# A change to a kernel

A Trainium2 kernel in raw Bass. Each change is traced through the code before it is run; then its result is given, and at the end why.

## The inputs

From the reference program:

~~~python
D_MODEL = 1024
BATCH = 1
SEQ = 256
DEPTH = 1
PLE_DIM = 256
D_FF = 2816
FFN_RES_WEIGHT = 0.5
NORM_EPS = 1e-6
Q_BLOCK = 128
MLA_HEADS = 8
MLA_NOPE = 64
MLA_ROPE = 32
MLA_QK = MLA_NOPE + MLA_ROPE
MLA_V = 64
Q_LORA = 384
KV_LORA = 256
ROPE_BASE = 10000.0
SB_HEADS = 8
SB_HEAD_DIM = 64
SB_WIDTH = SB_HEADS * SB_HEAD_DIM
MLA_WIDTH = MLA_HEADS * MLA_V
COL_CQ = Q_LORA
COL_CKV = KV_LORA
COL_KROPE = MLA_ROPE
COL_SB = 3 * SB_WIDTH
COL_GATES = 2 * D_MODEL
IN_COLS = COL_CQ + COL_CKV + COL_KROPE + COL_SB + COL_GATES
SPLITS = list(np.cumsum([COL_CQ, COL_CKV, COL_KROPE, COL_SB])[:])
DEPTH_2 = 2
N_A_LAYERS = DEPTH_2 // 2
N_B_LAYERS = DEPTH_2 - N_A_LAYERS
N_HEADS = 16
HEAD_DIM = 64
N_KV_GROUPS = 4
HEADS_PER_GROUP = N_HEADS // N_KV_GROUPS
D_FF_2 = 4 * D_MODEL
CONV_WIDTH = 3
CMP_BLOCK = 32
CMP_STRIDE = 16
SEL_BLOCK = 64
SEL_TOP_N = 16
WINDOW = 512
PHI_HIDDEN = 256
N_BUCKETS = 32
MAX_DISTANCE = 128
EPS = 1e-6
NEG_INF = -1e30
FORCED_SCORE = 1e9
def setup_inputs(seed=0):
    out = dict(first_inputs(seed))
    for name, value in second_inputs(seed + 1).items():
        if name != "x":
            out[name + "_2"] = value
    return out
def setup_inputs(seed=0):
    import zlib
    import numpy as np
    out = dict(_drawn_inputs(seed))
    spreads = {}
    factors = {'ffn1_norm': 5.319,
     'mix_norm': 4.787,
     'q_latent_norm': 8.0,
     'kv_latent_norm': 8.0,
     'q_head_norm': 8.0,
     'k_head_norm': 8.0,
     'ffn2_norm': 16.116,
     'ple_norm': 200.0,
     'kv_norm_2': 10.466,
     'cmp_pe_k_2': 200.0,
     'cmp_pe_v_2': 155.781,
     'rel_bias_2': 9.742,
     'norm_mix_2': 3.404,
     'norm_mlp_2': 8.0,
     'p': 5.334,
     'w_ple_gate': 7.445,
     'w_ple_proj': 5.198}
    for name, (base, spread) in spreads.items():
        noise = np.random.default_rng([zlib.crc32(name.encode()), seed]).standard_normal(out[name].shape)
        drawn = base * np.exp(spread * noise) if base else spread * noise
        out[name] = __import__('jax').numpy.asarray(drawn.astype(out[name].dtype))
    for name, factor in factors.items():
        out[name] = (out[name] * factor).astype(out[name].dtype)
    return out
~~~

## The kernel

This version passes the check below. Parts that the changes do not touch are left out, as marked.

~~~python
from contextlib import ExitStack
import numpy as np
import concourse.bass as bass
from concourse import mybir
F32 = mybir.dt.float32
F32R = mybir.dt.float32r
BF16 = mybir.dt.bfloat16
I32 = mybir.dt.int32
ALU = mybir.AluOpType
ACT = mybir.ActivationFunctionType
AX = mybir.AxisListType
P = 128
S = 256
# ... lines 14 to 21 left out
HEADS, NOPE, ROPE = 8, 64, 32
QK = NOPE + ROPE
NCMP = S // 16 - 1
NVALID0 = 7
G_HEADS = 16
PAIRS = G_HEADS // 2
# ... lines 28 to 30 left out
_sizes = [("ffn1", FF + FF // 2), ("latent", 3), ("sb_q", 2), ("sb_k", 2), ("sb_v", 2), ("q_up", 2),
          ("kv_up", 1), ("gates", 8), ("branch", 4), ("w_out", 4), ("ffn2", FF + FF // 2),
          ("ple_gate0", 1), ("ple_proj", 1), ("ple_gate", 3), ("conv_in", 12), ("conv_out", 4), ("mlp0", 2 * MF),
          ("kv_raw", 2), ("k_att", 2), ("nsa_q0", 1), ("nsa_gate", 1), ("nsa_q1", 1), ("phi_k", 2),
          ("nsa_q2", 1), ("phi_v", 2), ("nsa_q3", 1), ("v_att", 2), ("nsa_out", 4), ("mlp1", 2 * MF)]
C, _at = {}, 0
for _name, _n in _sizes:
    C[_name] = _at
# ... lines 39 to 41 left out
NSA_Q = [C[f"nsa_q{j}"] for j in range(4)]
PHI = [C["phi_k"], C["phi_k"] + 1, C["phi_v"], C["phi_v"] + 1]
# ... lines 44 to 46 left out
_pieces = [("ffn1", 4), ("mix", 8), ("c_q", 2), ("c_kv", 1), ("o", 4), ("merged", 4), ("ffn2", 4), ("p", 1),
           ("ple", 8), ("mix0", 4), ("conv", 4), ("mlp0", 4), ("kv", 8), ("mix1", 4), ("blk_k", 1),
           ("blk_v", 1), ("o_nsa", 4), ("mlp1", 4)]
# ... lines 50 to 91 left out
class Steps:
    def __init__(self, eng, sem):
        self.eng, self.sem, self.n = eng, sem, 0
    def inc(self, ins):
        ins.then_inc(self.sem, 1)
        self.n = self.n + 1
    def wait(self):
        self.eng.wait_ge(self.sem, self.n)
    def done(self, ins):
        self.inc(ins)
        self.wait()
def program(nc, x_t, p_t, positions, weights, small, consts, rel_bias, bias_rows, bias_skew, out):
    with ExitStack() as ctx:
        def sb(name, shape, dt=F32):
            return ctx.enter_context(nc.sbuf_tensor(name, shape, dt))
        def sem(name):
            return ctx.enter_context(nc.semaphore(name))
# ... lines 109 to 119 left out
        heads = sb("heads", [P, 16, S])
        f_at = nc.sbuf_base
        x_f, y_f = sb("x_f", [P, KT, S]), sb("y_f", [P, KT, S])
        blk_k = nc.alloc_sbuf_tensor_at("blk_k", [P, 16, 2, 64], F32R, offset=f_at)
        y_hl = sb("y_hl", [P, KT, 2, S], F32R)
        hidden = nc.alloc_sbuf_tensor_at("hidden", [P, 2 * MF, 2, S], F32R, offset=over)
        second = sb("second", [P, 2, 2, S])
        x_h, x_l = x_hl[:, :, 0, :], x_hl[:, :, 1, :]
        y_h, y_l = y_hl[:, :, 0, :], y_hl[:, :, 1, :]
        blk_v = nc.alloc_sbuf_tensor_at("blk_v", [P, 16, 2, 64], F32R, offset=nc.sbuf_base)
# ... lines 130 to 133 left out
        r_lat = sb("r_lat", [P, 2, S])
# ... lines 135 to 147 left out
        raw_landed = [sem(f"raw_landed{i}") for i in range(RING)]
        hi_split, lo_split, chunk_used = sem("hi_split"), sem("lo_split"), sem("chunk_used")
        first_hi, first_lo = sem("first_hi"), sem("first_lo")
        x_in, small_in, con_in, relb_in, pos_in, p_in = (
            sem("x_in"), sem("small_in"), sem("con_in"), sem("relb_in"), sem("pos_in"), sem("p_in"))
        setup = sem("setup")
        sq_ready, ss_ready, ms_ready, r0_ready = sem("sq_ready"), sem("ss_ready"), sem("ms_ready"), sem("r0_ready")
        op_hi, op_lo = sem("op_hi"), sem("op_lo")
        second_out, sig_in = sem("second_out"), sem("sig_in")
        ffn_sig, hid_full, hid_hi, hid_lo = sem("ffn_sig"), sem("hid_full"), sem("hid_hi"), sem("hid_lo")
        acc_ready, h_upd, drained = sem("acc_ready"), sem("h_upd"), sem("drained")
        dve_step, act_step = sem("dve_step"), sem("act_step")
        ab_ready, sum_ready, r_ready, rt_mm, conv_full = (
            sem("ab_ready"), sem("sum_ready"), sem("r_ready"), sem("rt_mm"), sem("conv_full"))
        rope_ang, rope_sin = sem("rope_ang"), sem("rope_sin")
        sv_done, qk_raw, ss_head = sem("sv_done"), sem("qk_raw"), sem("ss_head")
        rq_mm, rq_done = sem("rq_mm"), sem("rq_done")
        r_head, bc_ready, normed, k_raw, kr_ready, kr_done = (
            sem("r_head"), sem("bc_ready"), sem("normed"), sem("k_raw"), sem("kr_ready"), sem("kr_done"))
        m_scores, m_max, m_exp, m_prob, m_pt, m_ptc, m_pv = (
            sem("m_scores"), sem("m_max"), sem("m_exp"), sem("m_prob"), sem("m_pt"), sem("m_ptc"), sem("m_pv"))
        s_z, s_abs, s_min, s_ln, s_l, s_e, s_x, s_a, s_pv = (
            sem("s_z"), sem("s_abs"), sem("s_min"), sem("s_ln"), sem("s_l"), sem("s_e"), sem("s_x"), sem("s_a"),
            sem("s_pv"))
        merged_done = sem("merged_done")
        ple_sig = sem("ple_sig")
        bias_ready, bias_out, bias_in = sem("bias_ready"), sem("bias_out"), sem("bias_in")
        bias_mm = sem("bias_mm")
        gates_done, ple_raw, g_raw = sem("gates_done"), sem("ple_raw"), sem("g_raw")
        kv_done, blk_ready = sem("kv_done"), sem("blk_ready")
        phi_t = sem("phi_t")
# ... lines 179 to 184 stand in the diff
            sem("c_scores"), sem("c_sub"), sem("c_exp"), sem("c_prob"), sem("c_pt"), sem("c_ptc"))
        n_scores, n_max, n_exp, n_pt, n_ptc, n_ptd, n_pv = (
            sem("n_scores"), sem("n_max"), sem("n_exp"), sem("n_pt"), sem("n_ptc"), sem("n_ptd"),
            sem("n_pv"))
        y_ready, stored = sem("y_ready"), sem("stored")
        def col(name, i=0, n=1):
            return par[:, SM[name] + i:SM[name] + i + n]
# ... lines 192 to 195 left out
        x_flat, sq_flat, y_flat = flat(x_f), flat(sq), flat(y_f)
        x_hlf = x_hl[:, :, :, :].rearrange("p a b c -> p (a b c)")
        x_hf, x_lf = x_hlf[:, 0:KT * S], x_hlf[:, KT * S:2 * KT * S]
        by_l = lambda ap: ap.rearrange("p (l n) -> p l n", l=16)
        phi_second, phi_sum = second[0:60, 0, :, :], second[0:60, 1, :, :]
        two = lambda ap: ap.rearrange("p (a b) -> p a b", a=2)
        r_two = r_sb[:, :].rearrange("p (a b) -> p a b", a=1).to_broadcast([P, 2, S])
# ... lines 203 to 218 left out
        c_p = y_flat[:, 0:1024].rearrange("p (q t g n) -> p q t g n", q=2, t=4, g=4)
        c_t = y_flat[:, 1024:2048]
        c_n = (NVALID0, NCMP)
        k_rs, kr_cos, kr_sin = t_ab[:, 0, :], hid_f[64:128, 0, :], hid_f[64:128, 1, :]
        q_mult, lat_sq = second[:, 0, 0, :], second[:, 0, 1, :]
# ... lines 224 to 227 left out
        lat_raw = heads[:, 0:5, :]
        n_q, n_ks, n_kw, n_vs, n_vw = heads[:, 0:8, :], heads[:, 8:10, :], heads[:, 10:12, :], heads[:, 12:14, :], heads[:, 14:16, :]
# ... lines 230 to 232 left out
        def n_parts(k):
            t, e = k // 2, k % 2
            far, own = n_far[t % 3][:, 512 * e:512 * e + 512], n_own[t % 3][:, 256 * e:256 * e + 256]
            return far[:, 0:256], far[:, 256:512], own[:, 0:128], own[:, 128:256]
        def n_scaled(eng, t, q):
            ap, n = (n_own[t % 3], 128) if q == 0 else (n_far[t % 3], 256)
            ap = ap.rearrange("p (e b n) -> p e b n", e=2, b=2)
# ... lines 240 to 246 stand in the diff
        def _(sp):
            sp.dma_start(h[:, :, :], x_t).then_inc(x_in, 16)
            sp.dma_start(par[:, :], small).then_inc(small_in, 16)
            for c in range(RING):
                sp.dma_start(raw[:, c, :], weights[c]).then_inc(raw_landed[c], 16)
            sp.dma_start(con[:, :], consts).then_inc(con_in, 16)
            sp.dma_start(relb[0:32, :], rel_bias).then_inc(relb_in, 16)
# ... lines 254 to 263 left out
        def _(pool):
# ... lines 265 to 289 left out
            pool.dma_start(heads[:, 0:2, :], p_t).then_inc(p_in, 16)
            pool.wait_ge(p_in, 16)
            low("ffn2")
            low("mlp0")
            pool.wait_ge(chunk_used, C["mlp0"] + 2 * MF)
            toeplitz = bass.AP(tensor=bias_skew, offset=P - 1, ap=[[LINE, P], [P * SKEW, G_HEADS], [1, S]])
            pool.dma_start(gate_or_bias[:, :, :], toeplitz).then_inc(bias_in, 16)
            pool.wait_ge(bias_in, 16)
            pool.wait_ge(op_lo, PC["mix1"] + 1)
            nc.gpsimd.memset(blk_k[:, :, :, 60:64].bitcast(F32), 0.0).then_inc(setup, 1)
# ... lines 300 to 306 stand in the diff
            low("mlp1")
        @block.scalar
        def _(act):
            st = Steps(act, act_step)
            def split(c, s, turn):
                act.wait_ge(raw_landed[s], 16 * turn)
                dst, src = w_hi[:, s, :], raw[:, s, :]
                if c is not None and c == C["nsa_gate"]:
                    dst, src = gate_parts(s)[0], gate_parts(s)[2]
                nc.scalar.activation(dst, src, ACT.Copy).then_inc(hi_split, 1)
            def nxt(c):
                if c + RING < N_CHUNKS:
                    act.wait_ge(chunk_used, c + 1)
                    split(c + RING, c % RING, (c + RING) // RING + 1)
# ... lines 321 to 327 left out
            def hi(dst, src, full_sem=None, full_value=None, free=None):
                if full_sem is not None:
                    act.wait_ge(full_sem, full_value)
                if free is not None:
                    act.wait_ge(chunk_used, free)
                nc.scalar.activation(dst, src, ACT.Copy).then_inc(op_hi, 1)
            def gained_hi(dst, src, name, a, b):
                for t in range(a, b):
                    ins = nc.scalar.activation(dst[:, t - a, :], src[:, t - a, :], ACT.Copy, scale=col(name, t))
                ins.then_inc(op_hi, 1)
            def rsqrt(name, rows=slice(0, P), load=True):
                if load:
                    nc.scalar.preload_act_table_set("natural_log_exp_and_others")
                act.wait_ge(ms_ready, NO[name] + 1)
                st.done(nc.scalar.activation(t_a[rows, :], t_m[rows, :], ACT.Ln))
                nc.scalar.activation(t_exp[rows, :], t_a[rows, :], ACT.Exp, scale=-0.5).then_inc(r0_ready, 1)
# ... lines 344 to 365 left out
            def second_half(stage, n, dst, src):
                nc.scalar.activation(dst, src, ACT.Copy).then_inc(second_out, 1)
            def ups(stage):
                c0, b, e0 = C[stage], HID[stage], 0 if stage == "ffn1" else FF
                for j in range(UPS[stage]):
# ... lines 371 to 376 left out
                    if stage in ("ffn1", "ffn2"):
# ... lines 378 to 382 left out
                        nc.scalar.activation(hidden[:, j, 0, :], hid_f[:, 0, :], ACT.Copy).then_inc(hid_hi, 1)
                    else:
                        act.wait_ge(hid_full, b + j + 1)
                        nc.scalar.activation(hidden[:, 2 * j:2 * j + 2, 0, :], hid_f[:, :, :],
                                             ACT.Copy).then_inc(hid_hi, 1)
# ... lines 388 to 412 left out
            for q in range(4):
                a = slice(512 * q, 512 * q + 512)
                nc.scalar.activation(w_hi[:, 0, a], raw[:, 0, a], ACT.Copy).then_inc(first_hi if q < 3 else hi_split, 1)
# ... lines 416 to 428 left out
            nc.scalar.activation(sq[:, 0:3, :], lat_raw[:, 0:3, :], ACT.Square).then_inc(sq_ready, 1)
            nc.scalar.activation(sq[:, 3:5, :], lat_raw[:, 3:5, :], ACT.Square).then_inc(sq_ready, 1)
            nc.scalar.activation(x_f[64:96, 4, :], k_rs[64:96, :], ACT.Square,
                                 scale=float(QK) ** -0.5).then_inc(sq_ready, 1)
            for j in range(4):
                nxt(C["sb_q"] + j)
            rsqrt("c_q")
# ... lines 436 to 447 stand in the diff
                    hd = 4 * j + 2 * t
                    nc.scalar.activation(sq[:, hd:hd + 2, :], two(bank[:, 2 - 2 * j + t, :]),
                                         ACT.Square).then_inc(sq_ready, 1)
                nxt(C["q_up"] + j)
# ... lines 452 to 458 stand in the diff
            def m_front(hd):
                act.wait_ge(m_max, hd + 1)
                for q in range(2):
                    c = slice(0, 128) if q == 0 else slice(128, 384)
                    o = 4 * (hd % 2) + q
                    nc.scalar.activation(m_p[hd % 2][:, c], m_p[hd % 2][:, c], ACT.Exp, scale=q_scale[:, q, hd:hd + 1],
                                         bias=stat[:, 8 + o:9 + o], accum_out=stat[:, 16 + o:17 + o]).then_inc(m_exp, 1)
            for hd in range(HEADS + 1):
# ... lines 467 to 475 left out
                if hd >= 1:
# ... lines 477 to 481 left out
                    nc.scalar.activation(m_t[(hd - 1) % 2], bank[:, 2, 0:384], ACT.Copy).then_inc(m_ptc, 1)
                if hd in gate_ends:
                    nxt(C["gates"] + gate_ends[hd])
                if hd >= 2 and hd % 2 == 0:
                    t = hd // 2 - 1
                    act.wait_ge(m_pv, 2 * hd)
                    hi(y_h[:, t:8:4, :], two(bank[:, 4 + t % 2, :]), s_pv, hd)
# ... lines 489 to 493 left out
            for half in range(2):
                nxt(C["branch"] + 2 * half)
                for j in range(2 * half, 2 * half + 2):
                    hi(x_h[:, 2 * j:2 * j + 2, :], x_f[:, 2 * j:2 * j + 2, :], merged_done, j + 1)
# ... lines 498 to 500 left out
            hi(x_h[:, 0:2, :], heads[:, 0:2, :], p_in, 16)
# ... lines 502 to 517 left out
            def conv_turn(i):
# ... lines 519 to 522 left out
                nc.scalar.activation(y_h[:, bass.ds(i * 2, 2), :], y_f[:, bass.ds(i * 2, 2), :], ACT.Copy).then_inc(op_hi, 1)
# ... lines 524 to 530 left out
            norm("mlp0", x_h, w, (w, w + 1, w + 2), w + 3)
            ups("mlp0")
            downs("mlp0", "kv", x_h)
            c = C["kv_raw"]
            nxt(c)
            for j in range(4):
                gained_hi(y_h[:, 2 * j:2 * j + 2, :], h[:, 2 * j:2 * j + 2, :], "mix1", 2 * j, 2 * j + 2)
# ... lines 538 to 554 stand in the diff
                act.wait_ge(phi_full, w + 1)
# ... lines 556 to 563 stand in the diff
            nc.scalar.preload_act_table_set("natural_log_exp_and_others")
            nxt(PHI[3])
            def n_exps(k):
                act.wait_ge(n_max, k + 1)
                ns = n_stat[k // 2 % 3]
                for m, ap in enumerate(n_parts(k)):
                    q, e, b = 1 - m // 2, k % 2, m % 2
                    nc.scalar.activation(ap, ap, ACT.Exp, scale=-1.0, bias=ns[:, 1, q, e, b:b + 1],
                                         accum_out=ns[:, 2, q, e, b:b + 1]).then_inc(n_exp, 1)
            def n_copies(t):
# ... lines 574 to 576 left out
                nc.scalar.activation(nsa_t[:, t % 2, 0, 0:512], bank[:, 5, :], ACT.Copy).then_inc(n_ptc, 1)
                if t % 2 == 0:
                    act.wait_ge(n_pt, 2 * t + 2)
                    nc.scalar.activation(nsa_t[:, t % 2, :, 512:768], two(bank[:, 7, :]), ACT.Copy).then_inc(n_ptx, 1)
            def v_in(w):
                act.wait_ge(chunk_used, C["v_att"] + w + 1)
                for t in range(2):
                    nc.scalar.activation((n_vs, n_vw)[w][:, t, :], bank[:, 6 + w, t * 256:t * 256 + 256], ACT.Copy,
                                         scale=r_tok[:, 0, t:t + 1]).then_inc(v_done, 1)
            nxt(NSA_Q[3])
# ... lines 587 to 598 left out
            for t in range(2, PAIRS + 2):
                if t < PAIRS:
                    n_exps(2 * t)
                n_copies(t - 2)
                if t < PAIRS:
                    n_exps(2 * t + 1)
                if t == 2:
                    act.wait_ge(c_pt, 1)
                    nc.scalar.activation(c_t[:, 512:1024], bank[:, 1, :], ACT.Copy).then_inc(c_ptc, 1)
                if t in (5, 7, 9):
                    m = (t - 5) // 2
                    hi(y_h[:, 2 * m:2 * m + 2, :], two(bank[:, m % 2, :]), n_pv, 2 * m + 2)
            hi(y_h[:, 6:8, :], two(bank[:, 1, :]), n_pv, PAIRS)
# ... lines 612 to 616 left out
        def _(dve):
# ... lines 618 to 622 left out
            def nxt(c):
                if c + RING == C["nsa_gate"]:
                    g_hi, g_lo, g_raw_ = gate_parts(c % RING)
                    dve.wait_ge(hi_split, c + RING + 1)
                    V.tensor_tensor(g_lo, g_raw_, g_hi.bitcast(F32), ALU.subtract).then_inc(lo_split, 1)
                elif c + RING < N_CHUNKS:
                    split(c % RING, c + RING + 1)
# ... lines 630 to 635 left out
            def lo(dst, src, hi_part):
                made[0] += 1
                dve.wait_ge(op_hi, made[0])
                V.tensor_tensor(dst, src, hi_part.bitcast(F32), ALU.subtract).then_inc(op_lo, 1)
# ... lines 640 to 759 left out
                st.done(V.tensor_scalar(tab, tab, cst("shift", 1), None, ALU.add))
                V.tensor_scalar(tab, tab, pi, -pi, ALU.min, ALU.max).then_inc(rope_ang, 1)
            def rope_tables():
                dve.wait_ge(rope_sin, 1)
                st.done(V.tensor_scalar(rope_keys, rope_keys, cst("sign", 1), None, ALU.mult))
                dve.wait_ge(setup, 5)
                V.tensor_copy(rope_query[64:96, :], rope_keys[64:96, :])
# ... lines 767 to 775 stand in the diff
                                               in1=rope_keys[0:64, :], op0=ALU.mult, op1=ALU.mult))
                V.tensor_tensor(kr_cos, kr_cos, kr_sin, ALU.add).then_inc(kr_ready, 1)
            dve.wait_ge(small_in, 16)
            dve.wait_ge(x_in, 16)
            for j in range(4):
                operand_piece("ffn1", x_h, x_l, j)
            for q in range(4):
# ... lines 783 to 815 left out
            V.tensor_tensor(sq[:, 3, :], sq[:, 3, :], sq[:, 4, :], ALU.add).then_inc(sum_ready, 1)
            for j in range(4):
                c = C["sb_q"] + j
                dve.wait_ge(chunk_used, c + 1)
                b = two(bank[:, TURN + (DRAIN["sb"] + j) % 3, :])
                V.scalar_tensor_tensor(out=y_f[:, 2 * j:2 * j + 2, :], in0=b, scalar=0.125 if j < 2 else 1.0,
                                       in1=r_two, op0=ALU.mult, op1=ALU.mult).then_inc(drained, 1)
# ... lines 823 to 837 stand in the diff
                for t in range(2):
                    hd = 4 * j + 2 * t
                    dve.wait_ge(sq_ready, SQ["head"] + 2 * j + t + 2)
                    V.tensor_tensor(heads[:, hd:hd + 2, :], two(bank[:, 2 - 2 * j + t, :]),
                                    q_mult.rearrange("p (a b) -> p a b", a=1).to_broadcast([P, 2, S]),
                                    ALU.mult).then_inc(qk_raw, 1)
                nxt(C["q_up"] + j)
            dve.wait_ge(ss_ready, NO["head"] + 1)
            st.done(V.tensor_tensor(t_a[:, :], bank[:, SUMS, 0:S], lat_sq, ALU.mult))
            V.scalar_tensor_tensor(out=t_m[:, :], in0=t_a[:, :], scalar=EPS, in1=bank[:, SUMS, S:2 * S], op0=ALU.add,
                                   op1=ALU.add).then_inc(ms_ready, 1)
            def keys_in(t):
                b = two(bank[:, 4 + t, :])
                dve.wait_ge(sq_ready, SQ["head"] + t + 6)
                for e in range(2):
                    k = heads[0:NOPE, 8 + 4 * t + e:8 + 4 * t + e + 3:2, :]
                    rows = slice(64 * e, 64 * e + 64)
                    lat = r_lat[rows, 1:2, :].to_broadcast([64, 2, S])
                    V.scalar_tensor_tensor(out=k, in0=b[rows], scalar=col("k_head")[rows], in1=lat, op0=ALU.mult,
                                           op1=ALU.mult).then_inc(qk_raw, 1)
            def normed_keys(p):
                dve.wait_ge(bc_ready, p // 2 + 1)
                y = heads[:, 8 + 2 * p:10 + 2 * p, :]
                V.tensor_tensor(y, y, two(bank[:, key_bank[p], :]), ALU.mult).then_inc(normed, 1)
            keys_in(0)
            newton("head", t_b[:, :], r_head)
            keys_in(1)
            dve.wait_ge(rq_mm, 1)
            r_q = bank[:, 0, 0:S].rearrange("p (t g i) -> p t i g", t=2, g=4)[:, :, 0:4, 0:2]
            for dst, factor_of_q in ((q_scale, float(QK) ** -0.5), (q_minus, -float(QK) ** -0.5)):
                V.tensor_scalar(dst.rearrange("p t (i g) -> p t i g", g=2), r_q, factor_of_q, None,
                                ALU.mult).then_inc(rq_done, 1)
            dve.wait_ge(kr_done, 1)
            for p in range(2):
                normed_keys(p)
            dve.wait_ge(chunk_used, C["kv_up"] + 1)
            for t in range(2):
                V.tensor_scalar(mv[:, t, :], bank[:, 2 + t, :], r_tok[:, 1, t:t + 1], None, ALU.mult).then_inc(qk_raw, 1)
            for p in range(2, 4):
                normed_keys(p)
            def gates_in(j):
                dve.wait_ge(chunk_used, C["gates"] + j + 1)
# ... lines 880 to 887 stand in the diff
                if hd < HEADS:
                    dve.wait_ge(s_z, hd + 1)
                    dve.wait_ge(s_abs, hd + 1)
                    V.tensor_scalar(s_m, bank[:, z_bank[hd % 2], 0:384], -1.0, 0.0, ALU.mult, ALU.min).then_inc(s_min, 1)
                    dve.wait_ge(m_scores, hd + 1)
                    mp = m_p[hd % 2]
                    if hd >= 2:
# ... lines 895 to 908 left out
                if hd < HEADS:
# ... lines 910 to 914 left out
                    lm = s_lm.rearrange("p (a b) -> p a b", a=3)[:, 0:3:2, :]
                    one = con[:, CN["tri"]:CN["tri"] + P].rearrange("p (a b) -> p a b", a=1).to_broadcast([P, 2, P])
                    st.done(V.tensor_tensor(s_m.rearrange("p (a b) -> p a b", a=3)[:, 0:3:2, :], lm, one, ALU.mult))
                    V.tensor_tensor(lm, lm, s_m.rearrange("p (a b) -> p a b", a=3)[:, 0:3:2, :],
                                    ALU.subtract).then_inc(s_l, 1)
                    dve.wait_ge(m_exp, 2 * hd + 2)
                    st.done(V.reciprocal(stat[:, 24 + o:26 + o], stat[:, 16 + o:18 + o]))
# ... lines 922 to 927 stand in the diff
                    t = hd // 2 - 1
                    lo(y_l[:, t:8:4, :], two(bank[:, 4 + t % 2, :]), y_h[:, t:8:4, :])
            gates_in(7)
            dve.wait_ge(gates_done, 4)
            mla = (hid_f, sq[:, 2:4, :])
            for half in range(2):
                c = C["branch"] + 2 * half
# ... lines 935 to 949 left out
                for j in range(2 * half, 2 * half + 2):
                    lo(x_l[:, 2 * j:2 * j + 2, :], x_f[:, 2 * j:2 * j + 2, :], x_h[:, 2 * j:2 * j + 2, :])
# ... lines 952 to 954 left out
            lo(x_l[:, 0:2, :], heads[:, 0:2, :], x_h[:, 0:2, :])
# ... lines 956 to 1027 left out
            def blocks(w, halves):
                dve.wait_ge(kv_done, w + 1)
                pe = col("pe_k" if w == 0 else "pe_v", 0, 16)
                for half in halves:
                    for e in range(2):
                        rows = slice(64 * half, 64 * half + 64)
                        src = kv_f[w][64 * e:64 * e + 64, :, :].rearrange("p a (n l) -> p l a n", l=16)
                        dst = y_flat[rows, 960 * w:960 * w + 960].rearrange("p (l g n) -> p l g n", l=16, g=4)
                        V.tensor_tensor(dst[:, :, e:4:2, :], src[:, :, :, half:half + NCMP],
                                        pe[rows, :].rearrange("p (l a n) -> p l a n", a=1, n=1).to_broadcast(
                                            [64, 16, 2, NCMP]), ALU.add).then_inc(blk_ready, 1)
            def keys_in(w):
                dve.wait_ge(chunk_used, C["k_att"] + w + 1)
                V.tensor_tensor((n_ks, n_kw)[w], two(bank[:, (6, 0)[w], :]), r_two, ALU.mult).then_inc(kv_done, 1)
            for w in range(2):
                raw_in(w)
# ... lines 1044 to 1072 stand in the diff
            V.memset(mv[:, 1, 0:64], 0.0)
            def phi_silu(w):
                dve.wait_ge(phi_low, w + 1)
                V.tensor_tensor(phi_sum[:, w, :], bank[0:60, PHI_BANK[w], 0:256], phi_second[:, w, :],
                                ALU.add).then_inc(phi_full, 1)
                dve.wait_ge(phi_full, w + 1)
# ... lines 1079 to 1085 stand in the diff
            phi_silu(1)
            nxt(PHI[3])
            dve.wait_ge(bias_in, 16)
            def n_tops(k):
                t, e, ns = k // 2, k % 2, n_stat[k // 2 % 3]
                bias = gate_or_bias[:, NSA_ORDER[k], :]
                dve.wait_ge(n_scores, k + 1)
# ... lines 1093 to 1102 left out
            def n_factors(t):
# ... lines 1104 to 1109 left out
                V.tensor_tensor(ns[:, 3], ns[:, 3], g, ALU.mult).then_inc(n_fac, 1)
# ... lines 1111 to 1123 left out
            for e in range(2):
                rows = slice(64 * e, 64 * e + 64)
                src = bank[rows, 0, 256:288].rearrange("p (a b) -> p a b", a=2)
                ins = V.tensor_copy(k_cmp[rows, :, e, 0:NCMP], src[:, :, 0:NCMP])
            ins.then_inc(cmp_done, 1)
            for g in range(4):
                rows = slice(32 * g, 32 * g + NCMP)
                ins = V.tensor_copy(v_cmp[rows, :], bank[rows, 0, 320:384])
            ins.then_inc(cmp_done, 1)
            nxt(NSA_Q[3])
# ... lines 1134 to 1138 left out
            for q in range(2):
# ... lines 1140 to 1145 left out
                mx = c_max[:, q, :].rearrange("p (t g n) -> p t g n", t=4, n=1).to_broadcast([P, 4, 4, c_n[q]])
# ... lines 1147 to 1154 left out
            for q in range(2):
                g0 = nsa_g[:, q, 0:48:3].rearrange("p (g t) -> p t g", g=4)
                st.done(V.tensor_tensor(by_head(c_fac[:, q, :]), by_head(c_rec[:, q, :]), g0, ALU.mult))
                c = c_p[:, q, :, :, 0:c_n[q]]
                fac = c_fac[:, q, :].rearrange("p (t g n) -> p t g n", t=4, n=1).to_broadcast([P, 4, 4, c_n[q]])
                V.tensor_tensor(c, c, fac, ALU.mult).then_inc(c_prob, 1)
            nxt(C["v_att"])
            for t in range(2, PAIRS + 2):
                if t < PAIRS:
# ... lines 1164 to 1176 stand in the diff
                    lo(y_l[:, 2 * m:2 * m + 2, :], two(bank[:, m % 2, :]), y_h[:, 2 * m:2 * m + 2, :])
            lo(y_l[:, 6:8, :], two(bank[:, 1, :]), y_h[:, 6:8, :])
            project_out("nsa_out", "mlp1", x_h, x_l)
            factor("mlp1")
            st.done(V.tensor_tensor(t_b[:, :], r_sb[:, :], r_sb[:, :], ALU.mult))
            ups("mlp1")
            downs("mlp1", 1.0, "final", None, None)
# ... lines 1184 to 1190 left out
        def _(pe):
# ... lines 1192 to 1311 left out
            for j in range(2):
                arrived(C["sb_v"] + j + 1)
                tokens((C["sb_v"] + j) % RING, lambda t: bank[:, t, :], 512, range(4 * j, 4 * j + 4), x_hl, 0,
                       j == 0, j == 1).then_inc(chunk_used, 1)
            transposed_factors(1, r_sb, r_lat[:, 1, :])
# ... lines 1317 to 1326 left out
            arrived(C["kv_up"] + 1)
            s = C["kv_up"] % RING
# ... lines 1329 to 1333 left out
            for hd in range(8):
                if hd % 2 == 0:
                    pe.wait_ge(sq_ready, SQ["head"] + hd // 2 + 2)
                rows = slice(32 * (hd % 2), 32 * (hd % 2) + 32)
                mm(bank[rows, SUMS, 0:S], cst("pick", 32, 31 - hd // 2), sq[:, hd, :], start=hd < 2, stop=hd >= 6, **kw)
            pe.wait_ge(sq_ready, SQ["head"] + 7)
            for o in range(4):
                rows = slice(64 + 32 * (o % 2), 96 + 32 * (o % 2))
                mm(bank[rows, SUMS, 0:S], cst("pick_two", 32, 31 - 2 * (o // 2)), x_f[:, o, :], start=o < 2, stop=o >= 2, **kw)
# ... lines 1343 to 1347 left out
            def gate_steps(a, b):
                for n in range(a, b):
                    u, k = n // KT, n % KT
                    j, t = u // 2, u % 2
                    c = C["gates"] + j
                    if t == 0 and k == 0:
                        arrived(c + 1)
                        if j == 1:
                            pe.wait_ge(ms_ready, NO["head"] + 1)
                        if j >= 2:
                            pe.wait_ge(drained, DRAIN["gates"] + j - 1)
                    last = product(bank[:, 6 + j % 2, t * S:(t + 1) * S], c % RING, k * 256 + t * P, P, x_hl[:, k, :, :], k == 0, k == KT - 1)
                    if t == 1 and k == KT - 1:
                        last.then_inc(chunk_used, 1)
            def key_factors(first):
                for e in range(2):
                    for p in (first, first + 1):
                        at = 64 + 32 * (p % 2)
                        one = CN["ident"] + at + 2 * (p // 2) + e
# ... lines 1367 to 1380 stand in the diff
                if hd < HEADS:
                    if hd >= 1:
                        pe.wait_ge(m_max, hd)
                    if hd == 1:
                        pe.wait_ge(normed, 4)
                    q, k = heads[:, hd, :], heads[:, 8 + hd, :]
                    mm(bank[:, 0, 0:128], q[:, 0:128], k[:, 0:128], start=True, stop=True)
                    mm(bank[:, 0, 128:384], q[:, 128:256], k, start=True, stop=True).then_inc(m_scores, 1)
                    if hd >= 2:
                        pe.wait_ge(s_x, hd - 1)
                    z = bank[:, z_bank[hd % 2], :]
                    r = slice(64 * (hd % 2), 64 * (hd % 2) + 64)
                    q, k = sb_q[r, hd // 2, :], sb_k[r, hd // 2, :]
                    mm(z[:, 0:256], k[:, 0:128], q, start=True, stop=False, **kw)
                    mm(z[:, 256:384], k[:, 128:256], q[:, 128:256], start=False, stop=False, **kw).then_inc(s_z, 1)
# ... lines 1396 to 1402 stand in the diff
                    pe.wait_ge(s_l, g + 1)
                    e = bank[:, z_bank[g % 2], :]
                    mm(e[:, 0:384], cst("tri", P), s_lm, start=False, stop=False, **kw)
                    mm(e[:, 128:256], ones[:, :], s_lm[:, 256:384], start=False, stop=True, **kw).then_inc(s_e, 1)
                    pe.wait_ge(m_prob, g + 1)
                    if g >= 1:
                        pe.wait_ge(m_ptc, g)
                    mp, b2 = m_p[g % 2], bank[:, 2, :]
# ... lines 1411 to 1417 stand in the diff
                    if g >= 4 and g % 2 == 0:
                        pe.wait_ge(op_lo, PC["o"] + g // 2 - 1)
                    pe.wait_ge(s_a, g + 1)
                    om, mt = bank[r, ob, 0:S], m_t[g % 2]
                    os, sp_ = bank[64 - 64 * (g % 2):128 - 64 * (g % 2), ob, S:2 * S], s_p[g % 2]
                    mm(om, mv[:, 0, cols], mt[:, 0:256], start=True, stop=False, **kw)
                    mm(os, sv[:, 0, cols], sp_[:, 0:256], start=True, stop=False, **kw)
                    mm(om[:, 128:256], mv[:, 1, cols], mt[:, 256:384], start=False, stop=True, **kw).then_inc(m_pv, 2)
                    mm(os[:, 128:256], sv[:, 1, cols], sp_[:, 256:384], start=False, stop=True, **kw).then_inc(s_pv, 1)
            gate_steps(124, 128)
# ... lines 1428 to 1471 left out
            project("k_att", [6, 0], x_hl, None)
# ... lines 1473 to 1475 left out
            def query(j):
                c = NSA_Q[j]
                arrived(c + 1)
                pair(c % RING, NSA_Q_BANK[j], y_hl, "mix1" if j == 0 else None).then_inc(chunk_used, 1)
            def n_score(t):
# ... lines 1481 to 1483 left out
                def piece(e, o, tok, keys):
                    r = slice(64 * e, 64 * e + 64)
                    return mm(o, n_q[r, t, tok], heads[r, keys[0], keys[1]], start=True, stop=True, **kw)
# ... lines 1487 to 1490 left out
                piece(1, bank[:, 3, 0:256], q1, sel)
                piece(0, bank[:, 2, 0:256], q1, sel)
                piece(1, bank[:, 3, 256:512], q1, win)
                piece(0, bank[:, 2, 256:512], q1, win).then_inc(n_scores, 1)
                pe.wait_ge(n_near, t + 1)
                piece(1, bank[:, 4, 256:512], q0, near).then_inc(n_scores, 1)
# ... lines 1497 to 1504 stand in the diff
                    a, b = bank[:, 5 + e, :], bank[:, 7, 256 * e:256 * e + 256]
                    T(a[:, 0:128], s0, ident)
                    T(a[:, 128:256], s1[:, 0:128], ident)
                    T(a[:, 256:384], w0, ident)
                    T(a[:, 384:512], w1[:, 0:128], ident)
                    T(b[:, 0:128], s1[:, 128:256], ident)
# ... lines 1511 to 1549 left out
            def compress(w):
                pe.wait_ge(op_lo, PC["blk_k"] + w + 1)
                for half in range(2):
                    c = PHI[2 * w + half]
                    arrived(c + 1)
                    for l in range(8):
                        o = bank[:, PHI_BANK[w], 0:256]
                        both = (blk_k, blk_v)[w][:, 8 * half + l, :, :].rearrange("p a b -> p (a b)")
# ... lines 1558 to 1605 left out
            for t in range(2, PAIRS + 3):
                if t < PAIRS:
# ... lines 1608 to 1610 left out
                if t - 2 < PAIRS:
                    n_turn(t - 2)
                if t == 2:
                    for q in range(2):
                        pe.wait_ge(c_prob, q + 1)
                        for i in range(4):
                            at = (i % 2) * S + q * P
                            ins = T(bank[:, i // 2, at:at + P],
                                    y_flat[:, 512 * q + 128 * i:512 * q + 128 * i + 128], ident)
# ... lines 1620 to 1629 left out
def make_constants():
# ... lines 1631 to 1647 left out
    pick[:QK, 31] = 1.0
# ... lines 1649 to 1662 left out
def pack_weights(w):
# ... lines 1664 to 1669 left out
    def rows(a, kt=None):
        return a.reshape(-1, P, a.shape[1]).transpose(1, 0, 2)
    def pairs(a):
        for n in range(0, a.shape[1], 256):
            add(rows(a[:, n:n + 256]))
# ... lines 1675 to 1677 left out
    def ffn(w_in, w_out):
        n = FF * P
        for f in range(FF):
            add(rows(np.concatenate([w_in[:, f * P:f * P + P], w_in[:, n + f * P:n + f * P + P]], 1)))
        down(w_out)
    def mlp(w1, w2):
        for j in range(MF):
            add(rows(w1[:, 256 * j:256 * j + 256]))
# ... lines 1686 to 1692 left out
    for j in range(2):
        add(rows(w_in[512 * j:512 * j + 512, 1696:2208]))
    q = w["w_q_up"][0].reshape(384, HEADS, QK)
    q = np.concatenate([q, q[:, :, 80:], q[:, :, 64:80]], 2)
    for j in range(2):
        add(rows(q[:, 4 * j:4 * j + 4].reshape(384, 512)))
    kv = w["w_kv_up"][0].reshape(256, 8, 2, 64)
    add(rows(kv.transpose(0, 2, 1, 3).reshape(256, 1024)))
    pairs(w_in[:, 2208:])
    for half in range(2):
        for name in ("w_branch_mla", "w_branch_sb"):
# ... lines 1704 to 1706 left out
            add(rows(rows_of))
# ... lines 1708 to 1711 left out
    add(rows(w["w_ple_proj"][0]))
# ... lines 1713 to 1715 left out
    for i in range(4):
        for a, b in ((tile(1, 2 * i), tile(2, 2 * i)), (tile(1, 2 * i + 1), tile(2, 2 * i + 1)),
                     (tile(0, 2 * i), tile(0, 2 * i + 1))):
            add(rows(np.concatenate([a, b], 1)))
    pairs(w["a_w_out_2"][0])
    mlp(w["mlp_w1_2"][0], w["mlp_w2_2"][0])
    kv = lambda k: rows(w["w_kv_2"][:, 256 * k:256 * k + 256])
# ... lines 1723 to 1727 left out
    add(rows(np.concatenate([qg[:, D:], np.zeros((D, 16), np.float32)], 1)))
# ... lines 1729 to 1784 left out
~~~

## The check

Each version is built for the chip and then run in the instruction-level simulator with its race detector on. The run must end, and the outputs must be finite and agree with the reference within bounds. A version can fail by a data race, a semaphore race, a deadlock, NaN or inf, wrong values, a read of memory that it has not written, or a refusal by the build. The simulator fills memory that was never written with NaN and refuses most reads of bytes that still belong to an earlier tile. The race detector takes semaphore waits and drains, with what follows from them, as order. Queue order serves between TensorE's matmuls and transposes, except in the row-tile case below; on another engine it does not order a compute instruction's write after an earlier compute instruction's read, whatever the distance. It also counts as data races, when nothing orders them, two engines on one PSUM bank and 32-partition quadrant, reads included; two matmuls from different row tiles of one tiling mode into one bank and quadrant; and two Pool instructions in which different Q7 cores both read or both write the same 16 partitions, the cores being counted from each operand's start partition. A wait on an engine's compute instruction covers its earlier compute instructions. Most reads of SBUF or PSUM bytes last written under another tensor's name are refused, padding included.

## Change 1, to the kernel above

~~~diff
--- before.py
+++ after.py
@@ -179,6 +179,7 @@
         phi_sig, phi_hid, phi_mm, cmp_done = sem("phi_sig"), sem("phi_hid"), sem("phi_mm"), sem("cmp_done")
         q_done, g_sig = sem("q_done"), sem("g_sig")
         n_rec, n_fac, n_own_done, n_far_done = sem("n_rec"), sem("n_fac"), sem("n_own_done"), sem("n_far_done")
+        n_last = sem("n_last")
         phi_low, phi_full, g_low = sem("phi_low"), sem("phi_full"), sem("g_low")
         n_near, n_ptx, g_tr, v_done = sem("n_near"), sem("n_ptx"), sem("g_tr"), sem("v_done")
         c_scores, c_sub, c_exp, c_prob, c_pt, c_ptc = (
@@ -240,7 +241,8 @@
             fac = n_stat[t % 3][:, 3, q, :, :].rearrange("p e (b n) -> p e b n", n=1).to_broadcast([P, 2, 2, n])
             return eng.tensor_tensor(ap, ap, fac, ALU.mult)
         key_bank = (4, 5, 2, 3)
-        gate_ends = {0: 1, 2: 2, 3: 3, 4: 4, 6: 5, 7: 6}
+        gate_ends = {0: 1, 2: 2, 3: 3, 5: 4, 6: 5, 7: 6}
+        gate_at = (32, 44, 55, 67, 78, 90, 101, 113, 124)
         q_scale, q_minus = (stat[:, 32 + 16 * i:48 + 16 * i].rearrange("p (t h) -> p t h", t=2) for i in range(2))
         block = ctx.enter_context(nc.Block())
         @block.sync
@@ -300,7 +302,7 @@
             nc.gpsimd.memset(blk_v[:, :, :, 60:64].bitcast(F32), 0.0).then_inc(setup, 1)
             pool.wait_ge(op_lo, PC["blk_v"] + 1)
             nc.gpsimd.memset(y_flat[:, 0:1024], 0.0).then_inc(setup, 1)
-            for t in range(PAIRS):
+            for t in range(PAIRS - 1):
                 pool.wait_ge(n_fac, t + 1)
                 n_scaled(nc.gpsimd, t, 0).then_inc(n_own_done, 1)
                 n_scaled(nc.gpsimd, t, 1).then_inc(n_far_done, 1)
@@ -436,12 +438,9 @@
             rsqrt("c_kv", load=False)
             act.wait_ge(rope_ang, 1)
             nc.scalar.activation(rope_keys, rope_keys, ACT.Sin).then_inc(rope_sin, 1)
+            nc.scalar.preload_act_table_set("natural_log_exp_and_others")
             for j in range(2):
                 nxt(C["sb_v"] + j)
-            act.wait_ge(kr_ready, 1)
-            nc.scalar.activation(heads[64:128, 8:16, :],
-                                 kr_cos.rearrange("p (a b) -> p a b", a=1).to_broadcast([64, 8, S]),
-                                 ACT.Copy).then_inc(kr_done, 1)
             for j in range(2):
                 act.wait_ge(chunk_used, C["q_up"] + j + 1)
                 for t in range(2):
@@ -452,7 +451,10 @@
             act.wait_ge(k_raw, 1)
             for t in range(2):
                 nc.scalar.activation(x_f[:, 2 * t:2 * t + 2, :], two(bank[:, 4 + t, :]), ACT.Square).then_inc(sq_ready, 1)
-            nc.scalar.preload_act_table_set("natural_log_exp_and_others")
+            act.wait_ge(kr_ready, 1)
+            nc.scalar.activation(heads[64:128, 8:16, :],
+                                 kr_cos.rearrange("p (a b) -> p a b", a=1).to_broadcast([64, 8, S]),
+                                 ACT.Copy).then_inc(kr_done, 1)
             rsqrt("head", load=False)
             nxt(C["kv_up"])
             nxt(C["gates"])
@@ -538,17 +540,17 @@
             nxt(c + 1)
             for j in range(2):
                 nxt(C["k_att"] + j)
-            hi(blk_k[:, :, 0, 0:60], by_l(y_flat[:, 0:960]), blk_ready, 4)
+            hi(blk_k[:, :, 0, 0:60], by_l(y_flat[:, 0:960]), blk_ready, 6)
             nxt(NSA_Q[0])
             act.wait_ge(chunk_used, C["nsa_gate"] + 1)
             nc.scalar.activation(second[0:48, 0, 0, :], bank[64:112, 2, 0:S], ACT.Copy).then_inc(g_low, 1)
+            hi(blk_v[:, :, 0, 0:60], by_l(y_flat[:, 960:1920]), blk_ready, 8)
             nxt(C["nsa_gate"])
             nxt(NSA_Q[1])
             act.wait_ge(g_tr, 1)
             nc.scalar.activation(nsa_g[:, :, :], bank[:, 5, 0:96].rearrange("p (a b) -> p a b", a=2),
                                  ACT.Sigmoid).then_inc(g_sig, 1)
             nxt(PHI[0])
-            hi(blk_v[:, :, 0, 0:60], by_l(y_flat[:, 960:1920]), blk_ready, 8)
             def phi_gate(w):
                 act.wait_ge(chunk_used, PHI[2 * w + 1] + 1)
                 nc.scalar.activation(phi_second[:, w, :], bank[64:124, PHI_BANK[w], 0:256], ACT.Copy).then_inc(phi_low, 1)
@@ -556,8 +558,8 @@
                 if w == 1:
                     act.wait_ge(phi_hid, 1)
                 nc.scalar.activation(t_exp[0:60, :], phi_sum[:, w, :], ACT.Sigmoid).then_inc(phi_sig, 1)
+            nxt(PHI[1])
             phi_gate(0)
-            nxt(PHI[1])
             nxt(NSA_Q[2])
             nxt(PHI[2])
             phi_gate(1)
@@ -767,9 +769,12 @@
                 st.done(V.tensor_copy(rope_query[96:128, :], rope_keys[0:32, :]))
                 V.scalar_tensor_tensor(out=q_mult, in0=rope_query, scalar=col("q_head"), in1=r_lat[:, 0, :],
                                        op0=ALU.mult, op1=ALU.mult)
+            def latent_squares():
                 for i, rows in enumerate((slice(0, 64), slice(64, 128))):
-                    V.scalar_tensor_tensor(out=lat_sq[rows, :], in0=r_lat[rows, i, :], scalar=1.0 / QK,
-                                           in1=r_lat[rows, i, :], op0=ALU.mult, op1=ALU.mult)
+                    ins = V.scalar_tensor_tensor(out=lat_sq[rows, :], in0=r_lat[rows, i, :], scalar=1.0 / QK,
+                                                 in1=r_lat[rows, i, :], op0=ALU.mult, op1=ALU.mult)
+                st.done(ins)
+            def rotary_key():
                 V.scalar_tensor_tensor(out=kr_cos, in0=k_rs[64:128, :], scalar=col("k_rot")[64:128],
                                        in1=rope_keys[64:128, :], op0=ALU.mult, op1=ALU.mult)
                 st.done(V.scalar_tensor_tensor(out=kr_sin, in0=k_rs[0:64, :], scalar=col("k_rot")[0:64],
@@ -823,15 +828,17 @@
                 nxt(c)
             rsqrt("c_q", bank[:, SUMS, 0:S], width=384, r_out=r_lat[:, 0, :])
             rsqrt("c_kv", bank[:, 3, 0:S], width=256, r_out=r_lat[:, 1, :], last=r_ready)
+            rope_tables()
+            nxt(C["sb_v"])
             dve.wait_ge(rt_mm, 1)
             st.done(V.tensor_copy(r_tok[:, 0, :], bank[:, SUMS, 0:256:128]))
             st.done(V.tensor_copy(r_tok[:, 1, :], bank[:, SUMS, 256:512:128]))
             dve.wait_ge(chunk_used, C["sb_v"] + 2)
             for t in range(2):
                 V.tensor_scalar(sv[:, t, :], bank[:, t, :], r_tok[:, 0, t:t + 1], None, ALU.mult).then_inc(sv_done, 1)
-            for j in range(2):
-                nxt(C["sb_v"] + j)
-            rope_tables()
+            rotary_key()
+            nxt(C["sb_v"] + 1)
+            latent_squares()
             dve.wait_ge(kr_ready, 1)
             for j in range(2):
                 dve.wait_ge(chunk_used, C["q_up"] + j + 1)
@@ -880,8 +887,6 @@
                 V.tensor_tensor(gate[:, 2 * j:2 * j + 2, :], two(bank[:, 6 + j % 2, :]), r_two,
                                 ALU.mult).then_inc(drained, 1)
                 nxt(C["gates"] + j)
-            nxt(C["kv_up"])
-            gates_in(0)
             dve.wait_ge(rq_done, 2)
             for hd in range(HEADS + 1):
                 o = 4 * (hd % 2)
@@ -922,6 +927,9 @@
                     V.tensor_scalar(mp[:, 0:128], mp[:, 0:128], stat[:, 24 + o:25 + o], None, ALU.mult)
                     V.tensor_scalar(mp[:, 128:384], mp[:, 128:384], stat[:, 25 + o:26 + o], None,
                                     ALU.mult).then_inc(m_prob, 1)
+                if hd == 0:
+                    nxt(C["kv_up"])
+                    gates_in(0)
                 if hd in gate_ends:
                     gates_in(gate_ends[hd])
                 if hd >= 2 and hd % 2 == 0:
@@ -1044,29 +1052,32 @@
                 nxt(C["kv_raw"] + w)
                 for j in range(2 * w, 2 * w + 2):
                     operand_piece("mix1", y_h, y_l, j)
-            for w in range(2):
-                keys_in(w)
-                nxt(C["k_att"] + w)
-                blocks(0, (w,))
+            keys_in(0)
+            nxt(C["k_att"])
+            blocks(0, (0,))
+            blocks(1, (0,))
+            keys_in(1)
+            nxt(C["k_att"] + 1)
+            blocks(0, (1,))
             dve.wait_ge(rt_mm, 2)
             st.done(V.tensor_copy(r_tok[:, 0, :], bank[:, SUMS, 0:256:128]))
+            blocks(1, (1,))
             lo(blk_k[:, :, 1, 0:60], by_l(y_flat[:, 0:960]), blk_k[:, :, 0, 0:60])
             def query(j):
                 dve.wait_ge(chunk_used, NSA_Q[j] + 1)
                 V.scalar_tensor_tensor(out=n_q[:, 2 * j:2 * j + 2, :], in0=two(bank[:, NSA_Q_BANK[j], :]),
                                        scalar=0.125, in1=r_two, op0=ALU.mult, op1=ALU.mult).then_inc(q_done, 1)
+            nxt(NSA_Q[0])
             query(0)
-            nxt(NSA_Q[0])
             dve.wait_ge(g_low, 1)
             st.done(V.tensor_tensor(t_a[0:48, :], bank[0:48, 2, 0:S], second[0:48, 0, 0, :], ALU.add))
             V.tensor_tensor(t_a[0:48, :], t_a[0:48, :], r_sb[0:48, :], ALU.mult).then_inc(g_raw, 1)
             nxt(C["nsa_gate"])
-            blocks(1, (0,))
             query(1)
+            lo(blk_v[:, :, 1, 0:60], by_l(y_flat[:, 960:1920]), blk_v[:, :, 0, 0:60])
             nxt(NSA_Q[1])
-            blocks(1, (1,))
             nxt(PHI[0])
-            lo(blk_v[:, :, 1, 0:60], by_l(y_flat[:, 960:1920]), blk_v[:, :, 0, 0:60])
+            nxt(PHI[1])
             dve.wait_ge(g_sig, 1)
             g0 = nsa_g[:, 0, 0:48:3]
             st.done(V.tensor_scalar(g0, g0, cst("has_any", 1), None, ALU.mult))
@@ -1079,7 +1090,6 @@
                 dve.wait_ge(phi_sig, w + 1)
                 V.tensor_tensor(phi_h[:, w, :], phi_sum[:, w, :], t_exp[0:60, :], ALU.mult).then_inc(phi_hid, 1)
             phi_silu(0)
-            nxt(PHI[1])
             query(2)
             nxt(NSA_Q[2])
             nxt(PHI[2])
@@ -1164,13 +1174,17 @@
                     n_tops(2 * t)
                 if t - 1 < PAIRS:
                     n_factors(t - 1)
+                if t == PAIRS:
+                    dve.wait_ge(n_fac, PAIRS)
+                    n_scaled(V, PAIRS - 1, 0).then_inc(n_last, 1)
+                    n_scaled(V, PAIRS - 1, 1).then_inc(n_last, 1)
                 if t < PAIRS:
                     n_tops(2 * t + 1)
                 n_copies(t - 2)
                 if t == 2:
                     dve.wait_ge(c_pt, 1)
                     V.tensor_copy(c_t[:, 0:512], bank[:, 0, :]).then_inc(c_ptc, 1)
-                if t == PAIRS:
+                if t == PAIRS + 1:
                     nxt(C["v_att"] + 1)
                 if t in (5, 7, 9):
                     m = (t - 5) // 2
@@ -1367,14 +1381,14 @@
                         row = con[at:at + 32, one:one + 1].to_broadcast([32, P])
                         ins = mm(bank[:, key_bank[p], e * S:e * S + S], row, t_b[at:at + 32, :], start=True, stop=True, **kw)
                 ins.then_inc(bc_ready, 1)
-            gate_steps(0, 12)
+            gate_steps(0, 8)
             pe.wait_ge(r_head, 1)
             for t in range(2):
                 ins = nc.tensor.transpose(bank[:, 0, P * t:P * t + P], t_b[:, P * t:P * t + P], ident)
             ins.then_inc(rq_mm, 1)
             pe.wait_ge(qk_raw, 8)
             key_factors(0)
-            gate_steps(12, 20)
+            gate_steps(8, 16)
             pe.wait_ge(rq_done, 2)
             pe.wait_ge(normed, 1)
             for hd in range(HEADS + 1):
@@ -1396,7 +1410,7 @@
                 if hd == 0:
                     pe.wait_ge(qk_raw, 10)
                     key_factors(2)
-                    gate_steps(20, 36)
+                    gate_steps(16, 32)
                 if hd >= 1:
                     g = hd - 1
                     r = slice(64 * (g % 2), 64 * (g % 2) + 64)
@@ -1411,7 +1425,7 @@
                     for blk in range(3):
                         ins = nc.tensor.transpose(b2[:, blk * P:blk * P + P], mp[:, blk * P:blk * P + P], ident)
                     ins.then_inc(m_pt, 1)
-                    gate_steps(36 + 11 * g, 47 + 11 * g)
+                    gate_steps(gate_at[g], gate_at[g + 1])
                     cols = slice(g * 64, g * 64 + 64)
                     ob = 4 + g // 2 % 2
                     pe.wait_ge(m_ptc, g + 1)
@@ -1497,8 +1511,11 @@
             def n_turn(t):
                 for e in range(2):
                     (s1, w1, s0, w0) = n_parts(2 * t + e)
-                    pe.wait_ge(n_far_done, t + 1)
-                    pe.wait_ge(n_own_done, t + 1)
+                    if t < PAIRS - 1:
+                        pe.wait_ge(n_far_done, t + 1)
+                        pe.wait_ge(n_own_done, t + 1)
+                    else:
+                        pe.wait_ge(n_last, 2)
                     if t >= 1:
                         pe.wait_ge((n_ptc, n_ptd)[e], t)
                         pe.wait_ge(n_ptx, t)
~~~

### Trace

1. The hunks, in order.
 - New semaphore `n_last`.
 - `gate_ends` moves chunk 4 from hd 4 to hd 5. New table `gate_at`.
 - Pool scales `PAIRS - 1` = 7 pairs (`n_own`, `n_far`, `n_own_done`, `n_far_done`).
 - ACT: the table preload moves to just after Sin. The `kr_done` copy moves behind the q and k squares.
 - ACT: `blk_k` waits for `blk_ready` 6. `blk_v` moves ahead of `nxt(nsa_gate)`. `nxt(PHI[1])` precedes `phi_gate(0)`.
 - DVE: `rope_tables` is split into three parts and the first is moved ahead of `rt_mm`. `nxt(kv_up)` and `gates_in(0)` move into hd 0.
 - DVE: `blocks`, `keys_in`, `lo` and `nxt` are reordered. The last pair is scaled on V. `nxt(v_att+1)` moves to t = 9.
 - PE: new gate step ranges (banks 6 and 7), and `n_turn` waits for `n_last` at the last t.

2. Gate ranges on PE. The calls cover 0-8, 8-16, 16-32, then 32-44, 44-55, 55-67, 67-78, 78-90, 90-101, 101-113, 113-124, 124-128. `gate_at` has nine entries, and g = 7 reads indices 7 and 8. All 128 steps are issued once and in order.
 Chunk j ends at 16(j+1): chunk 0 before the loop, 1 at hd 0, 2 (48) at hd 2, 3 (64) at hd 3, 4 (80) at hd 5, 5 (96) at hd 6, 6 (112) at hd 7, 7 at the end. `gate_ends = {0: 1, 2: 2, 3: 3, 5: 4, 6: 5, 7: 6}` matches each.

3. Can the `drained` waits close a cycle? PE waits for `DRAIN["gates"] + j - 1` at step 16j, which means `gates_in(j-2)`.
 - j = 2 starts at 32, in hd 1, and needs `gates_in(0)` at the end of DVE's hd 0. The printed part of that iteration waits for `s_z`, `s_abs`, `m_scores` and `m_exp` 2. PE's share of these is issued in hd 0 before `gate_steps(16, 32)`.
 - j = 3 at 48 (hd 2) needs `gates_in(1)` from hd 0.
 - j = 4 at 64 (hd 3) needs `gates_in(2)` from hd 2.
 - j = 5 at 80 (hd 5) needs 3, from hd 3.
 - j = 6 at 96 (hd 6) needs 4, from hd 5.
 - j = 7 at 112 (hd 7) needs 5, from hd 6.
 Every producer sits in an earlier iteration, so no cycle forms. The same waits keep DVE's reads of bank 6 or 7 off PE's next write there. Chunk 1 still waits for `ms_ready` before its first write.

4. Does `nxt(C["kv_up"])` now come too late for an `arrived`? RING is left out. With RING = 2 the call fills gates+1, wanted at step 16 in PE's hd 0. DVE reaches the call after `m_exp` 2 and its hd 0 work, which uses only scores that PE issued before. DVE's `normed_keys(2)` needs `bc_ready` 2, from `key_factors(2)`, which PE issues before `gate_steps(16, 32)`. That needs `qk_raw` 10, made up of 4 + 2 + 2 + 2, the last two being the `mv` writes issued before. A larger RING wants the chunk later still. ACT's `nxt(C["gates"])` before its loop needs step 16, which PE reaches before its loop. This closes for what is printed. ACT's lines 467 to 475, which hold the start of its loop body, are left out.

5. Rope split. `rope_tables()` waits for `rope_sin` 1, which ACT gives after `rope_ang`, with no wait on sv. Then come `nxt(sb_v)` and `rt_mm`. ACT's `nxt(sb_v)` needs only `chunk_used` sb_v+1 from PE, and `r_ready` was already given, so `rt_mm` comes.
 `q_mult` is written without a wait. The following `st.done` on `r_tok` waits for a later DVE instruction and so covers it. `kr_cos` is covered by the `st.done` of `kr_sin`, and the add follows that. `latent_squares` ends in `st.done(ins)`, covering both row halves before `lat_sq` is read.

6. Do the sv writes now spoil `rope_keys`, which `rotary_key` reads after them? The old order wrote sv before `rope_tables`, unordered against ACT's Sin, so an overlap would already have been a race. `rope_query` was written after sv, and an overlap would have destroyed values PE reads later. The name definitions are partly left out, but the printed accesses give no overlap.

7. The `kr_done` copy on ACT. It waits for `kr_ready`, which DVE gives before `q_up`, so ACT cannot block it. It writes `heads[64:128, 8:16, :]`; DVE's `keys_in` writes partitions 0 to 63 of those heads. The first whole-height reader, `normed_keys`, stands behind `dve.wait_ge(kr_done, 1)`. `ms_ready` for head depends on `ss_ready`, not on this copy. `kr_cos` lies in `hid_f`, and no printed write to it falls between `kr_ready` and `kr_done`. Only Copy and Square run between the preload and the Ln; the Trainium skill (ScalarE: Activation LUTs) says cheap functions sit in every set as filler.

8. Block counts. Each `blocks(w, (half,))` increments twice: K half 0 gives 2, V half 0 gives 4, K half 1 gives 6, V half 1 gives 8. The `blk_k` copy needs both K halves, hence 6; `blk_v` waits for 8. Increments come from DVE alone, in order. A value of 4 would miss K half 1, so the changed constant is required.

9. Could `blocks(1, (0,))` hang on `kv_done` 2, when only `keys_in(0)` has run? `keys_in` increments `kv_done`, but both `raw_in(0)` and `raw_in(1)` precede. Their body is left out. `blocks` reads `kv_f[w]` and waits for w+1, which orders that read if `raw_in` counts there; were `keys_in` the sole source, `blocks(1, (0,))` would wait for 2 ahead of `keys_in(1)`. Nothing printed shows a hang.

10. Order of hi and lo. ACT issues `blk_k` then `blk_v`; DVE's `lo` takes them in that order, so `made` matches. `blk_v` hi needs `blk_ready` 8, which DVE gives before `lo(blk_k)`, so there is no cycle. Pool clears `y_flat[:, 0:1024]` after `op_lo` of `blk_v`; that lo follows both hi copies and both lo reads, so the earlier clear is ordered.

11. `nxt` moves.
 - DVE's `nxt(NSA_Q[0])` before `query(0)` waits for ACT's split, which needs only PE's first query.
 - DVE's `nxt(PHI[1])` now stands before the `g_sig` wait. ACT gives `g_sig`, then `nxt(PHI[0])`, `nxt(PHI[1])`. PE's `compress(0)` needs `op_lo` of `blk_k`, given before. ACT's `nxt(PHI[1])` no longer precedes a `phi_low` that it depends on, since it needs chunk use and the chunk's load, not `phi_low`.
 - `second[0:48, 0, 0, :]` is still overwritten by `phi_gate(0)` only after `g_tr`, hence after DVE's read through `g_raw`.

12. Last pair. At t = 8, `n_factors(7)` runs, then `dve.wait_ge(n_fac, PAIRS)` waits for the eighth increment, already issued on the same queue. It covers the write of `ns[:, 3]`. The scaled data came from ACT's exps, which the sums behind the factors need. The two V ops raise `n_last` to 2, and PE waits for 2 at t = 7 in both e passes. Pool's counts end at 7, which PE needs for t = 6. Operands are SBUF float32, legal for VectorE, with the same shapes as on Pool. `low("mlp1")` begins after `n_fac` 7 rather than 8. Its own waits are left out, though its input comes after the whole attention.

13. `nxt(v_att+1)` at t = 9 lies inside `range(2, 10)`. It fills a chunk of nsa_out or later, which PE wants after its attention loop.

14. Weighing. No printed line gives a lost wait, a mismatched count or a cycle. The riskiest new access is V's in-place scaling of the last pair, closed by `dve.wait_ge(n_fac, PAIRS)` before it and `pe.wait_ge(n_last, 2)` after it. The gate schedule is next, closed by the matching of step 2. Left-out bodies (`raw_in`, parts of the ACT loop, placement of overlays) leave some doubt. The forecast is a pass.

Verdict before the run: it passes the check (chance of passing: 84 in 100).

### Result

The version passed the check. It also gave the right result on a Trainium2 chip.

## Why change 1 passed

A near version failed with a data race:

~~~text
RaceCondition: Single-core race (core 0)
READ(second) without proper synchronization with prior op WRITE(second) which is DVE instruction #242, but this READ is only synchronized with DVE instructions through #241.
Prior Instruction I-2614 : DVE TensorScalarPtr out=[dt.float32@second_set+256:[[1024, 64], [1, 256]]] in=[dt.float32@r_lat_set:[[512, 64], [1, 256]], 0.010416666666666666, dt.float32@r_lat_set:[[512, 64], [1, 256]]] op0=AluOpType.mult reverse0=False op1=AluOpType.mult reverse1=False apply_transpose=False is_tensor_scalar_addr=False is_scalar_tensor_tensor=True is_tensor_tensor_scan=False negate_second_output=False 
[cut]
~~~

From that version to this one:

~~~diff
--- before.py
+++ after.py
@@ -772,6 +772,7 @@
             def latent_squares():
                 for i, rows in enumerate((slice(0, 64), slice(64, 128))):
-                    V.scalar_tensor_tensor(out=lat_sq[rows, :], in0=r_lat[rows, i, :], scalar=1.0 / QK,
-                                           in1=r_lat[rows, i, :], op0=ALU.mult, op1=ALU.mult)
+                    ins = V.scalar_tensor_tensor(out=lat_sq[rows, :], in0=r_lat[rows, i, :], scalar=1.0 / QK,
+                                                 in1=r_lat[rows, i, :], op0=ALU.mult, op1=ALU.mult)
+                st.done(ins)
             def rotary_key():
                 V.scalar_tensor_tensor(out=kr_cos, in0=k_rs[64:128, :], scalar=col("k_rot")[64:128],
~~~

The place where this could most easily have broken is `lat_sq`, a view of `second`. It is read by `st.done(V.tensor_tensor(t_a[:, :], bank[:, SUMS, 0:S], lat_sq, ALU.mult))`. Before the change, the two writes stood ahead of the `st.done` of `kr_sin`, whose wait covered them. The change moves them behind `rotary_key()` and `nxt(C["sb_v"] + 1)`. The following `dve.wait_ge(kr_ready, 1)` is met by the add in `rotary_key()`, which precedes them, so it no longer covers them.

The line that keeps it right is `st.done(ins)` in `latent_squares`. It waits on the second write, and by the check's stated rule that wait also covers the first.

The near version lacks only that line. Its message names a write of 64 partitions of `second` at offset 256, with both inputs at the start of `r_lat` and factor 0.0104 (1/96). That is the first `lat_sq` write, DVE #242. The read is synchronised only through #241, one instruction short. The message does not print the reader; it is likely the `t_a` product.

The deciding rule is in the message and in the Trainium skill (VectorE: DVE Perf Modes): a same-engine read after write is not made safe by queue order, and the skill reports stale reads without a semaphore between two consecutive DVE operations. Here other DVE instructions lie between the write and the likely reader, so harm on a chip is not shown (the near version was not run there).

The trace in hindsight. The forecast was right. Step 5 decided it: "`latent_squares` ends in `st.done(ins)`, covering both row halves before `lat_sq` is read". It did not single this out as the risk, nor note that `kr_ready` no longer covers these writes; step 14 ranked the last pair's scaling as riskiest instead. One phrase of step 11 is wrong: it says that ACT's `nxt(PHI[1])` "no longer precedes" a `phi_low`, but the diff moves it from behind `phi_gate(0)` to ahead of it, so it now precedes that `phi_low`. Its conclusion holds, since that `nxt` waits for chunk use and for the chunk's load, not for `phi_low`. The gate ends, the `blk_ready` values 2, 4, 6, 8, the `qk_raw` sum of 10 and the `n_last` count of 2 all hold. Steps 4, 6, 9, 12 and 13 rested partly on left-out lines: RING, the ACT loop start, the overlays, the body of `raw_in` and the waits of `low`. The pass settles these doubts for the check, and the chip run gave the right result.

To carry over. When a DVE write is moved out of a run that ended in `st.done`, check which later wait still covers it before the same engine reads it. A wait met by an earlier instruction, here `kr_ready`, does not.
